# A change to a kernel

A Trainium2 kernel in raw Bass. Each change is traced through the code before it is run; then its result is given, and at the end why.

## The inputs

From the reference program:

~~~python
D_MODEL = 1024
BATCH = 1
SEQ = 2048
DEPTH = 2
DEC_BATCH = 8
DEC_SEQ = 8
PAST_LEN = 8192
PAGE_SIZE = 128
N_EVEN = (DEPTH + 1) // 2
N_ODD = DEPTH // 2
A_WIDTH = D_MODEL // 2
A_HEAD_DIM = 64
A_HEADS = A_WIDTH // A_HEAD_DIM
A_DECAY_RANK = 64
A_ICLR_RANK = 64
A_SHIFT_W = 3 * A_WIDTH + A_DECAY_RANK + A_ICLR_RANK
GN_EPS = 64e-5
B_WIDTH = D_MODEL // 2
CONV_W = 3
EVEN_IN_W = A_SHIFT_W + A_WIDTH + 4 * B_WIDTH
EVEN_MIX_W = A_WIDTH + B_WIDTH
C_GROUPS = ((128, 1), (512, 4), (2048, 16))
N_C_GROUPS = len(C_GROUPS)
C_HEADS = 8
C_HEAD_DIM = 64
C_WIDTH = C_HEADS * C_HEAD_DIM
C_QKV_W = 3 * N_C_GROUPS * C_WIDTH
ODD_IN_W = C_QKV_W + C_WIDTH
ATTN_BLOCK = 128
LN_EPS = 1e-5
DEEPNORM_ALPHA = (2 * DEPTH) ** 0.25
DEEPNORM_BETA = (8 * DEPTH) ** -0.25
kernel_name = 'hybrid_rwkv7_shortconv_dilated_swa_step'
_drawn_inputs = setup_inputs
def setup_inputs(seed: int = 0) -> dict:
    key = jax.random.key(seed)
    ks = jax.random.split(key, 32)
    nrm = lambda k, shape, s: jax.random.normal(k, shape, jnp.float32) * s
    kv_shape = lambda w: (N_ODD, DEC_BATCH, min(w, PAST_LEN), 2, C_HEADS, C_HEAD_DIM)
    return {
        'x_prompt': nrm(ks[0], (BATCH, SEQ, D_MODEL), 1.0),
        'x_sample': nrm(ks[1], (DEC_BATCH, DEC_SEQ, D_MODEL), 1.0),
        'state_rwkv': nrm(ks[2], (N_EVEN, DEC_BATCH, A_HEADS, A_HEAD_DIM, A_HEAD_DIM), 0.1),
        'state_shift': nrm(ks[3], (N_EVEN, DEC_BATCH, A_SHIFT_W), 1.0),
        'state_conv': nrm(ks[4], (N_EVEN, DEC_BATCH, CONV_W - 1, B_WIDTH), 1.0),
        'cache_kv_w128': nrm(ks[5], kv_shape(128), 1.0),
        'cache_kv_w512': nrm(ks[6], kv_shape(512), 1.0),
        'cache_kv_w2048': nrm(ks[7], kv_shape(2048), 1.0),
        'even_w_in': nrm(ks[8], (N_EVEN, D_MODEL, EVEN_IN_W), D_MODEL ** -0.5),
        'even_w_out': nrm(ks[9], (N_EVEN, EVEN_MIX_W, D_MODEL), EVEN_MIX_W ** -0.5 * DEEPNORM_BETA),
        'rwkv_mu': jax.random.uniform(ks[10], (N_EVEN, A_SHIFT_W), jnp.float32),
        'rwkv_w0': -1.0 + nrm(ks[11], (N_EVEN, A_WIDTH), 0.5),
        'rwkv_w2': nrm(ks[12], (N_EVEN, A_DECAY_RANK, A_WIDTH), 0.1),
        'rwkv_a0': nrm(ks[13], (N_EVEN, A_WIDTH), 0.1),
        'rwkv_a2': nrm(ks[14], (N_EVEN, A_ICLR_RANK, A_WIDTH), 0.1),
        'rwkv_k_k': 0.85 + nrm(ks[15], (N_EVEN, A_WIDTH), 0.02),
        'rwkv_k_a': 1.0 + nrm(ks[16], (N_EVEN, A_WIDTH), 0.02),
        'rwkv_r_k': nrm(ks[17], (N_EVEN, A_HEADS, A_HEAD_DIM), 0.1),
        'rwkv_gn_g': 1.0 + nrm(ks[18], (N_EVEN, A_WIDTH), 0.02),
        'rwkv_gn_b': nrm(ks[19], (N_EVEN, A_WIDTH), 0.02),
        'conv_w': nrm(ks[20], (N_EVEN, CONV_W, B_WIDTH), CONV_W ** -0.5),
        'odd_w_in': nrm(ks[21], (N_ODD, D_MODEL, ODD_IN_W), D_MODEL ** -0.5),
        'odd_w_out': nrm(ks[22], (N_ODD, C_WIDTH, D_MODEL), C_WIDTH ** -0.5 * DEEPNORM_BETA),
        'ln_g': 1.0 + nrm(ks[23], (DEPTH, D_MODEL), 0.02),
        'ln_b': nrm(ks[24], (DEPTH, D_MODEL), 0.02),
    }
def setup_inputs(seed=0):
    import zlib
    import numpy as np
    out = dict(_drawn_inputs(seed))
    spreads = {}
    factors = {}
    for name, (base, spread) in spreads.items():
        noise = np.random.default_rng([zlib.crc32(name.encode()), seed]).standard_normal(out[name].shape)
        drawn = base * np.exp(spread * noise) if base else spread * noise
        out[name] = __import__('jax').numpy.asarray(drawn.astype(out[name].dtype))
    for name, factor in factors.items():
        out[name] = (out[name] * factor).astype(out[name].dtype)
    return out
~~~

## The kernel

This version passes the check below. Parts that the changes do not touch are left out, as marked.

~~~python
import concourse.bass as bass
from concourse import mybir
from contextlib import ExitStack
FP32 = mybir.dt.float32
FP32R = mybir.dt.float32r
ALU = mybir.AluOpType
ACT = mybir.ActivationFunctionType
AX = mybir.AxisListType
P = 128
D = 1024
KD = D // P
SEQ = 2048
NPT = SEQ // P
DB, DT = 8, 8
NS = DB * DT
# ... lines 16 to 18 left out
H, HD = 8, 64
AW = H * HD
SHIFT_W = 3 * AW + 2 * HD
EVEN_W = SHIFT_W + AW + 4 * AW
NG = 3
ODD_W = 3 * NG * AW + AW
PAD = 2
R0, K0, V0, L0, ZA0, B0, C0, HH0, ZB0 = 0, AW, 2 * AW, 3 * AW, SHIFT_W, SHIFT_W + AW, SHIFT_W + 2 * AW, \
    SHIFT_W + 3 * AW, SHIFT_W + 4 * AW
SLOTS = 2
def each_tile(eng, body, tail=True):
# ... lines 30 to 34 left out
class Sems(dict):
    def __init__(self, nc, ctx, phase, names, own={}):
        self.nc, self.own = nc, own
        self.update(own)
        for n in names.split():
            self[n] = ctx.enter_context(nc.semaphore(f"{phase}_{n}"))
        ctx.callback(self.clear)
    def clear(self):
        with self.nc.Block() as block:
            @block.sync
            def _(sp):
                for n, sem in self.items():
                    if n not in self.own:
                        sp.sem_clear(sem)
def transpose_in(nc, x_prompt, x_sample, x_high, x_low, ident, p_pad, ps_pad, state_shift, state_conv, sw):
    with ExitStack() as ctx:
# ... lines 51 to 57 left out
        def _(pool):
# ... lines 59 to 65 left out
            for dst, src in ((p_pad[0:PAD, C0:C0 + 2 * AW], zeros[:, 0:2 * AW]), (p_pad[PAD - 1:PAD, 0:SHIFT_W], zeros[0:1, :]),
                             (ps_pad[:, 0:PAD, HH0:HH0 + AW], ones[:]), (ps_pad[:, 0:PAD, C0:HH0], state_conv),
                             (ps_pad[:, PAD - 1, 0:SHIFT_W], state_shift)):
                pool.dma_start(dst, src).then_inc(s["padded"], 16)
            pool.wait_ge(s["padded"], 16 * 5)
        @block.sync
        def _(sp):
            def load(t, b, u):
                sp.wait_ge(s["transposed"], t + 1)
                src = x_prompt[0, bass.ds(t * P, P), :] if u is not PAIRS else x_sample.rearrange("b t d -> (b t) d")
                rows = P if u is not PAIRS else NS
                sp.dma_start(xin[0:rows, b, :], src).then_inc(s[f"x_loaded{b}"], 16)
            each_tile(sp, load)
        @block.tensor
        def _(pe):
            pe.sem_inc(s["transposed"], SLOTS)
            pe.wait_ge(s["ident"], 1)
            def turn(t, b, u):
                rows = P if u is not PAIRS else NS
                pe.wait_ge(s[f"x_loaded{b}"], 16 * (u + 1))
                pe.wait_ge(s["split"], 2 * t + 2)
# ... lines 87 to 95 left out
        def _(dve):
            dve.sem_inc(s["split"], 2 * SLOTS)
            def low(t, b, u):
                for i, (src, high, dst) in enumerate(halves(t, b, P if u is not PAIRS else NS)):
                    dve.wait_ge(s["high"], 2 * t + i + 1)
                    nc.vector.tensor_tensor(dst, src, high.bitcast(FP32), ALU.subtract).then_inc(s["split"], 1)
            each_tile(dve, low)
        @block.scalar
        def _(act):
            def high(t, b, u):
                act.wait_ge(s["transposed"], t + 1 + SLOTS)
                for src, dst, _ in halves(t, b, P if u is not PAIRS else NS):
                    nc.scalar.copy(dst, src).then_inc(s["high"], 1)
            each_tile(act, high)
def project_in(nc, ph, x_high, x_low, w, cw, n_chunks, p_prompt, p_sample, sw, beside=None):
    NB = 4
    PER = NPT // NB
    with ExitStack() as ctx:
# ... lines 114 to 119 left out
        s = Sems(nc, ctx, ph, "one w_high w_split chunk_done tile_done even_out odd_out "
                              "stored0 stored1 stored2 stored3 stored4",
                 {f"w_loaded{b}": sw[f"{ph}_w_loaded{b}"] for b in range(SLOTS)})
        n_even, n_odd = NPT // 2 + 1, NPT // 2
        def each_chunk(eng, body):
            with eng.Fori(0, n_chunks // 2) as i:
# ... lines 126 to 129 left out
        def _(pool):
            def load(c, b, u):
                pool.wait_ge(s["w_split"], c + 1)
                pool.wait_ge(s["chunk_done"], c + 1)
                pool.dma_start(wc[:], w[:, bass.ds(c * cw, cw)].rearrange("(k p) n -> p k n", p=P))\
                    .then_inc(s[f"w_loaded{b}"], 16)
                pool.wait_ge(s[f"w_loaded{b}"], 16 * (u + 1))
                nc.gpsimd.tensor_tensor(w_high[:, b, :, :].rearrange("p k n -> p (k n)"), wc[:].rearrange("p k n -> p (k n)"),
                                        one[:].broadcast_to([P, KD * cw]), ALU.mult).then_inc(s["w_high"], 1)
                pool.wait_ge(s["w_high"], c + 1)
                nc.gpsimd.tensor_tensor(w_low[:, b, :, :], wc[:], w_high[:, b, :, :].bitcast(FP32), ALU.subtract)\
                    .then_inc(s["w_split"], 1)
# ... lines 142 to 144 left out
            each_chunk(pool, load)
        @block.tensor
        def _(pe):
            pe.sem_inc(s["chunk_done"], SLOTS)
            def chunk(c, b, u):
                pe.wait_ge(s["w_split"], c + 2)
                for t in range(NTILE):
                    bank, rows = (t % NB, P) if t < NPT else (NB, NS)
                    if t % 2 == 0:
                        pe.wait_ge(s["even_out"], c * n_even + 1 + (max(t - NB + 2, 0) // 2))
                    else:
                        pe.wait_ge(s["odd_out"], c * n_odd + 1 + (max(t - NB + 1, 0) // 2))
                    for k in range(KD):
                        for i, (x, y) in enumerate(((x_high, w_high), (x_high, w_low), (x_low, w_high))):
                            mm = nc.tensor.matmul(ps[bank][0:rows, 0:cw], x[:, k, t * P:t * P + rows], y[:, b, k, :],
                                                  start=(k == 0 and i == 0), stop=(k == KD - 1 and i == 2))
                    if t < NPT:
                        mm.then_inc(s["tile_done"], 1)
# ... lines 163 to 169 stand in the diff
                    beside(eng, u)
                for t in range(parity, NTILE, 2):
                    bank, rows = (t % NB, P) if t < NPT else (NB, NS)
                    if t < NPT:
                        eng.wait_ge(s["tile_done"], c * NPT + t + 1)
                        eng.wait_ge(s[f"stored{bank}"], 16 * (c * PER + t // NB) + 1)
                    else:
                        eng.wait_ge(s["chunk_done"], c + 1 + SLOTS)
                        eng.wait_ge(s[f"stored{bank}"], 16 * c + 1)
                    copy(stage[0:rows, bank, :], ps[bank][0:rows, 0:cw]).then_inc(out_sem, 1)
# ... lines 180 to 189 stand in the diff
                sp.sem_inc(s[f"stored{b}"], 1)
            def chunk(c, b, u):
                for t in range(NTILE):
                    bank, rows = (t % NB, P) if t < NPT else (NB, NS)
                    if t % 2 == 0:
                        sp.wait_ge(s["even_out"], c * n_even + t // 2 + 2)
                    else:
                        sp.wait_ge(s["odd_out"], c * n_odd + t // 2 + 2)
                    cols = bass.ds(c * cw, cw)
                    dst = p_prompt[t * P:t * P + rows, cols] if t < NPT else p_sample[:, :, cols]
                    sp.dma_start(dst, stage[0:rows, bank, :]).then_inc(s[f"stored{bank}"], 16)
            each_chunk(sp, chunk)
            for b in range(NB):
                sp.wait_ge(s[f"stored{b}"], 16 * n_chunks * PER + 1)
            sp.wait_ge(s[f"stored{NB}"], 16 * n_chunks + 1)
CHUNK = 64
NCH = P // CHUNK
HP = H // 2
# ... lines 208 to 217 left out
    before = same & (i[:, None] < i[None, :])
# ... lines 219 to 225 left out
class Chain:
    def __init__(self, eng, sem, per_tile):
        self.eng, self.sem, self.per_tile = eng, sem, per_tile
    def start(self, t, n=0):
        self.t, self.n = t, n
    def __call__(self, ins):
        self.n += 1
        ins.then_inc(self.sem, 1)
        self.eng.wait_ge(self.sem, self.t * self.per_tile + self.n)
# ... lines 235 to 244 left out
def even_mix(nc, ident, p_pad, ps_pad, consts, state_rwkv, rw, conv_w, y_prompt, y_sample, scan_in, scan_y,
             state_p_out, state_s_out, shift_p_out, shift_s_out, conv_p_out, conv_s_out, sw):
    mu, w0, w2, a0, a2, k_k, k_a, r_k, gn_g, gn_b = rw
    with ExitStack() as ctx:
        def sb(name, shape):
            return ctx.enter_context(nc.sbuf_tensor(f"em_{name}", shape, FP32))
# ... lines 251 to 272 left out
        AM = sb("AM", [P, H, 4, P])
# ... lines 274 to 292 left out
        sa = AM[:, 7, 0, 0:32]
# ... lines 294 to 315 left out
        def walk(eng, step, peeled=1):
# ... lines 317 to 328 left out
        def _(sp):
            row = lambda a: a.rearrange("(o n) -> o n", o=1)
            sp.wait_ge(s["zero"], 2)
            def load(t, b):
                n = rows_of(t)
                for dst, j, lo, hi in ((cur, 0, 0, EVEN_W), (ps, 1, 0, SHIFT_W)):
                    src = (ps_pad[:, PAD - j:PAD - j + DT, lo:hi] if n == NS else p_pad[bass.ds(t * P + PAD - j, P), lo:hi])
                    sp.dma_start(dst[0:n, b, :], src).then_inc(s[f"loaded{b}"], 16)
            def load_ch(t):
                n = rows_of(t)
                for dst, j in ((ch1, 1), (ch2, 2)):
                    src = ps_pad[:, PAD - j:PAD - j + DT, C0:ZB0] if n == NS else p_pad[bass.ds(t * P + PAD - j, P), C0:ZB0]
                    sp.dma_start(dst[0:n, :], src).then_inc(s["ch_loaded"], 16)
            def store(t, b):
                sp.wait_ge(s["gated"], t + 1)
                n = rows_of(t)
                dst = y_sample if n == NS else y_prompt[bass.ds(t * P, P), :]
                sp.dma_start(dst, yout[0:n, b, :]).then_inc(s["stored"], 16)
            load(0, 0)
            load_ch(0)
            for dst, src in ((mu_b[:], row(mu)), *[(par[:, j, :], row(a)) for j, a in
                             enumerate((w0, a0, k_k, k_a, r_k.rearrange("h d -> (h d)"), gn_g, gn_b,
                                        conv_w[0], conv_w[1], conv_w[2]))]):
                sp.dma_start(dst, src.broadcast_to([P, src.shape[1]])).then_inc(s["cst"], 16)
# ... lines 353 to 355 left out
            sp.sem_inc(s["stored"], 32)
# ... lines 357 to 378 left out
            sp.wait_ge(s["stored"], 16 * (NTILE + 2))
            sp.wait_ge(s["state_out"], 16 * STATE_OUTS)
        @block.gpsimd
        def _(pool):
            g = nc.gpsimd
            ch_s, ch_c, ch_f = (Chain(pool, s[f"pool_{c}"], n) for c, n in (("s", 2), ("c", 11), ("f", 2)))
            g.memset(w2a2[:].rearrange("p a n -> p (a n)"), 0.0).then_inc(s["zero"], 1)
            g.memset(ZR[:].rearrange("p a b c d -> p (a b c d)"), 0.0).then_inc(s["zero"], 1)
            g.memset(half[:], -0.5).then_inc(s["half"], 1)
            pool.wait_ge(s["half"], 1)
            pool.wait_ge(s["zero"], 2)
            pool.wait_ge(s["cst"], 16 * CSTS)
            def shift(t, b, u):
# ... lines 392 to 401 left out
                g.tensor_tensor(x[:, 0:V0], x[:, 0:V0], c[:, 0:V0], ALU.add).then_inc(s["shifted"], 1)
# ... lines 403 to 408 left out
            def conv(t, b):
# ... lines 410 to 426 left out
                pool.wait_ge(s["stored"], 16 * (t + 1))
# ... lines 428 to 461 left out
            def step(t, b, u):
# ... lines 463 to 469 left out
                if isinstance(t, int) and t == NPT - 2:
                    pool.dma_start(conv_p_out, u0[P - 2:P, :]).then_inc(s["conv_out"], 16)
                    pool.wait_ge(s["conv_out"], 16)
            walk(pool, step)
            for q in range(DB):
                pool.dma_start(conv_s_out[q], u0[DT * q + DT - 2:DT * q + DT, :]).then_inc(s["conv_s_out"], 16)
# ... lines 476 to 483 left out
            pool.wait_ge(s["conv_s_out"], 16 * DB)
        @block.vector
        def _(dve):
# ... lines 487 to 491 left out
            def prep_k(t, b):
# ... lines 493 to 495 left out
                v.tensor_tensor(kk[0:n], ps[0:n, b, K0:V0], par[0:n, KK, :], ALU.mult).then_inc(s["kk"], 1)
# ... lines 497 to 506 left out
            def prep_kp(t, b):
                n = rows_of(t)
                k, a = ps[0:n, b, K0:V0], wa[0:n, AW:]
                dve.wait_ge(s["tanh"], t + 1)
# ... lines 511 to 516 left out
            def prep_ld(t):
                n = rows_of(t)
                dve.wait_ge(s["tanh"], t + 1)
# ... lines 520 to 914 left out
def project_out(nc, ph, ident, y_prompt, y_sample, width, w, x_prompt, x_sample, ln_g, ln_b, out_prompt, out_sample, xT=None):
    KW = width // P
    HALF = D // 2
    with ExitStack() as ctx:
        def sb(name, shape):
            return ctx.enter_context(nc.sbuf_tensor(f"{ph}_{name}", shape, FP32))
# ... lines 921 to 935 left out
        def _(sp):
# ... lines 937 to 940 left out
            def load_x(t, b, last=False):
                sp.wait_ge(s["stored"], 16 * (t + 1))
# ... lines 943 to 946 left out
            def store(t, b, last=False):
                sp.wait_ge(s["normed"], t + 1)
                dst = out_sample if last else out_prompt[bass.ds(t * P, P), :]
                sp.dma_start(dst, res[0:rows(last), b, :]).then_inc(s["stored"], 16)
            sp.sem_inc(s["stored"], 16 * SLOTS)
# ... lines 952 to 954 left out
            for dst, a in ((g_b, ln_g), (b_b, ln_b)):
                sp.dma_start(dst[:], a.rearrange("(o n) -> o n", o=1).broadcast_to([P, D])).then_inc(s["w"], 16)
# ... lines 957 to 968 left out
            sp.wait_ge(s["stored"], 16 * (NTILE + 2))
# ... lines 970 to 1062 left out
        def _(act):
            def tile(t, b, u, last=False):
# ... lines 1065 to 1067 left out
                for j in range(KW // 4):
                    nc.scalar.copy(yT[:, 4 * j:4 * j + 4, 0:n], bank[j][:].rearrange("p (k t) -> p k t", t=P)[:, :, 0:n])\
                        .then_inc(s[f"yT{j}"], 1)
            def behind(t, b, last=False):
                if xT is not None:
                    act.wait_ge(s["x_T"], t + 1 + SLOTS)
                    for src, high, _ in halves(t, rows(last)):
                        nc.scalar.copy(high, src).then_inc(s["x_high"], 1)
# ... lines 1076 to 1094 left out
SCALE = HD ** -0.5
NEG = -1e30
ST_W = AW + 2 * H
# ... lines 1098 to 1102 left out
def window_attention(nc, ident, p1, mask_in, stats_out, sw, beside):
    VS = 4
    HEADS = ((0, 1), (2, 3), (4, 5), (6, 7))
    with ExitStack() as ctx:
        def sb(name, shape):
            return ctx.enter_context(nc.sbuf_tensor(f"wa_{name}", shape, FP32))
        mask = sb("mask", [P, 2 * P])
        q_in, k_in = sb("q", [P, SLOTS, AW]), sb("k", [P, SLOTS, AW])
        v_in = sb("v", [P, VS, AW])
        qT = sb("qT", [P, SLOTS, 2, HP, P])
        kT = sb("kT", [P, VS, HP, P])
        sm = sb("sm", [P, 2, H, 2 * P])
# ... lines 1115 to 1128 stand in the diff
                for j in range(4):
                    step(n0 + j, j, u, has[j], before if j == 0 else has[j - 1], *rows(j))
            G0, G1, G2 = NPT // 4, 4, 4
            yes, no = True, False
            four(0, 0, lambda j: (j * P, 1), (no, yes, yes, yes), None)
            with eng.Fori(1, G0) as i:
                four(4 * i, i, lambda j: (i * 4 * P + j * P, 1), (yes,) * 4, yes)
            with eng.Fori(0, G1) as i:
                four(4 * i + NPT, i + G0, lambda j: (i + j * 4 * P, 4), (no, yes, yes, yes), yes)
            four(2 * NPT, G0 + G1, lambda j: (j, 16), (no,) * 4, yes)
            with eng.Fori(1, G2 - 1) as i:
# ... lines 1140 to 1142 left out
        def more(n):
            return not (isinstance(n, int) and n == 3 * NPT - 1)
        @block.sync
        def _(sp):
# ... lines 1147 to 1154 left out
            def load(n, j, u, has, before, row, d):
                g = DIL.index(d)
                b = j % 2
                if before is not None:
                    if not isinstance(n, int) or n >= 2:
                        sp.wait_ge(s["k_T"], n - 1)
                for a, c in ((q_in, 0), (k_in, NG * AW)):
                    sp.dma_start(a[:, b, :], rows(p1, j, row, d, c + g * AW, c + (g + 1) * AW)).then_inc(s[f"loadqk{b}"], 16)
                if not isinstance(n, int) or n >= VS:
                    sp.wait_ge(s["values"], n - VS + 2)
                sp.dma_start(v_in[:, j, :], rows(p1, j, row, d, 2 * NG * AW + g * AW, 2 * NG * AW + (g + 1) * AW))\
                    .then_inc(s[f"loadv{j}"], 16)
            walk(sp, load, lambda n: None)
        @block.tensor
        def _(pe):
            mm, tr = nc.tensor.matmul, nc.tensor.transpose
            pe.wait_ge(s["mask"], 16)
            pe.wait_ge(s["zero"], 1)
# ... lines 1173 to 1185 left out
            def scores(n, j, has, before, i):
# ... lines 1187 to 1190 left out
                if before is not None:
                    pe.wait_ge(s["sm"], H * (n - 1) + 2 * i + 2)
# ... lines 1193 to 1197 left out
                m.then_inc(s["scores"], 1)
            def turn_e(n, j, has, i):
                pe.wait_ge(s["ex"], H * n + 2 * i + 2)
# ... lines 1201 to 1219 left out
            def step(n, j, u, has, before, row, d):
# ... lines 1221 to 1225 left out
                for i in range(len(HEADS)):
# ... lines 1227 to 1230 left out
                    scores(n, j, has, before, i)
# ... lines 1232 to 1243 left out
        def copy_qT(eng, copy, n, j, e):
            r = slice(HD * e, HD * e + HD)
            eng.wait_ge(s["q_T"], n + 1)
            copy(qT[r, j % 2, e, :, :].rearrange("p a b -> p (a b)"), b_qk[r]).then_inc(s[f"qT{e}"], 1)
        def copy_eT(eng, copy, n, j, has, i):
            eng.wait_ge(s[f"e_T{i % 2}"], 2 * n + i // 2 + 1)
            if i < 2:
                if not (isinstance(n, int) and n == 0):
                    eng.wait_ge(s["values"], n)
            src = b_e[i % 2][:].rearrange("p (q c t) -> p q c t", q=2, c=2)
            dst = eT[:, i % 2, :, :].rearrange("p q (c t) -> p q c t", c=2)
            lo = 0 if has else 1
            copy(dst[:, :, lo:, :], src[:, :, lo:, :]).then_inc(s[f"eT{i % 2}"], 1)
        @block.vector
        def _(dve):
            v = nc.vector
            dve.wait_ge(s["mask"], 16)
            dve.wait_ge(s["zero"], 1)
# ... lines 1262 to 1264 left out
            def scores(n, j, u, has, i):
                lo = 0 if has else P
                dve.wait_ge(s["scores"], 4 * n + i + 1)
                v.memset(spare[:, i:i + 1], 0.0)
                for q, h in enumerate(HEADS[i]):
                    v.tensor_tensor_reduce(out=sm[:, j % 2, h, lo:], in0=b_s[i][:, q * 2 * P + lo:(q + 1) * 2 * P],
# ... lines 1271 to 1280 stand in the diff
                    copy_kT(0, 0)
                if more(n):
                    copy_qT(dve, v.tensor_copy, n + 1, (j + 1) % 4, 0)
                for i in range(len(HEADS)):
                    if before is not None and i % 2 == 0:
                        copy_eT(dve, v.tensor_copy, n - 1, (j - 1) % 4, before, i)
                    scores(n, j, u, has, i)
# ... lines 1288 to 1292 left out
            walk(dve, step, last)
        @block.scalar
        def _(act):
            a = nc.scalar
            beside(act)
            act.wait_ge(s["zero"], 1)
            def exps(n, j, has, i):
# ... lines 1300 to 1310 stand in the diff
                if more(n):
                    copy_qT(act, a.copy, n + 1, (j + 1) % 4, 1)
                for i in range(len(HEADS)):
                    if before is not None and i % 2:
                        copy_eT(act, a.copy, n - 1, (j - 1) % 4, before, i)
                        if i == 3:
                            copy_out(n - 1, (j - 1) % 4)
                    exps(n, j, has, i)
            def last(n):
                for i in (1, 3):
                    copy_eT(act, a.copy, n - 1, 3, False, i)
                copy_out(n - 1, 3)
            walk(act, step, last)
        @block.gpsimd
        def _(pool):
            nc.gpsimd.memset(qT[:].rearrange("p a b c d -> p (a b c d)"), 0.0).then_inc(s["zero"], 1)
            def store(n, j, u, has, before, row, d):
                g = DIL.index(d)
                pool.wait_ge(s["out"], n + 1)
                if d == 1:
                    dst = stats_out[bass.ds(row, P), g, :]
                elif d == 4:
                    dst = stats_out[j * 4 * P:(j + 1) * 4 * P, g, :].rearrange("(i d) n -> d i n", d=d)
# ... lines 1334 to 1343 stand in the diff
        def sb(name, shape):
            return ctx.enter_context(nc.sbuf_tensor(f"mw_{name}", shape, FP32))
        st = sb("st", [P, SLOTS, NG, ST_W])
        z, tz, zh, gate = sb("z", [P, SLOTS, AW]), sb("tz", [P, AW]), sb("zh", [P, AW]), sb("gate", [P, AW])
        low = sb("low", [P, H])
        w, wd = sb("w", [P, NG, H]), sb("wd", [P, NG, H])
        den = sb("den", [P, H])
        part, o = sb("part", [P, AW]), sb("o", [P, SLOTS, AW])
        s = Sems(nc, ctx, "mw", "loaded0 loaded1 tanh gate diff weights merged gated stored read dve pool")
        block = ctx.enter_context(nc.Block())
        @block.sync
        def _(sp):
            def load(t, b, last=False):
                if last:
                    sp.dma_start(o[0:NS, b, :], o_sample).then_inc(s[f"loaded{b}"], 16)
                    sp.dma_start(z[0:NS, b, :], p1_sample[:, :, Z0:].rearrange("b t n -> (b t) n")).then_inc(s[f"loaded{b}"], 16)
                else:
                    sp.dma_start(st[:, b, :, :], stats[bass.ds(t * P, P), :, :]).then_inc(s[f"loaded{b}"], 16)
                    sp.dma_start(z[:, b, :], p1[bass.ds(t * P, P), Z0:]).then_inc(s[f"loaded{b}"], 16)
            def store(t, b, last=False):
                sp.wait_ge(s["gated"], t + 1)
                if last:
                    sp.dma_start(y_sample, o[0:NS, b, :]).then_inc(s["stored"], 16)
                else:
                    sp.dma_start(y_prompt[bass.ds(t * P, P), :], o[:, b, :]).then_inc(s["stored"], 16)
            sp.sem_inc(s["stored"], 32)
            for b in range(SLOTS):
# ... lines 1371 to 1378 stand in the diff
            store(NPT - 1, 1)
            store(NPT, 0, last=True)
            sp.wait_ge(s["stored"], 16 * (NTILE + 2))
        @block.scalar
        def _(act):
            def gate_in(t, b, u):
                n = NS if u is PAIRS else P
# ... lines 1386 to 1388 left out
                nc.scalar.activation(tz[0:n], z[0:n, b, :], ACT.Tanh, scale=0.5).then_inc(s["tanh"], 1)
            def tile(t, b, u):
                gate_in(t, b, u)
                act.wait_ge(s["diff"], t + 1)
                nc.scalar.activation(w[:], w[:], ACT.Exp, scale=-1.0).then_inc(s["weights"], 1)
# ... lines 1394 to 1396 left out
        def _(dve):
            v = nc.vector
            ch = Chain(dve, s["dve"], 10)
            def tile(t, b, u):
# ... lines 1401 to 1413 left out
                dve.wait_ge(s["stored"], 16 * (t + 1))
                for g in range(NG):
                    dst = part if g else o[:, b, :]
                    m = v.tensor_tensor(heads(dst if not g else part[:]), heads(x[:, g, 0:AW]), over(w[:, g, :], HD), ALU.mult)
                    if g < 2:
                        ch(m)
                    else:
                        m.then_inc(s["read"], 1)
                        dve.wait_ge(s["read"], t + 1)
# ... lines 1423 to 1429 left out
        def _(pool):
# ... lines 1431 to 1433 left out
            def tile(t, b, u):
# ... lines 1435 to 1437 left out
                pool.wait_ge(s["tanh"], t + 1)
# ... lines 1439 to 1464 left out
def sample_attention(nc, ident, p1s, caches, old_mask, new_mask, own_in, o_out):
    R = H * DT
# ... lines 1467 to 1469 left out
    COLS = NQ * QW + NEW_W
    N_OLD = 13
    with ExitStack() as ctx:
        def sb(name, shape):
            return ctx.enter_context(nc.sbuf_tensor(f"sa_{name}", shape, FP32))
# ... lines 1475 to 1482 left out
        nm = sb("nm", [R, SLOTS, NEW_W])
        sm, ex = sb("sm", [R, COLS]), sb("ex", [R, COLS])
        mx, neg, den, rden = sb("mx", [R, 4]), sb("neg", [R, 1]), sb("den", [R, 1]), sb("rden", [R, 1])
        spare = sb("spare", [R, 1])
        ET = sb("ET", [P, 16, R])
        own = sb("own", [P, AW + DT])
# ... lines 1489 to 1495 stand in the diff
        def walk(eng, step, finish):
            step(0, 0, 0)
            step(1, 1, 0)
            with eng.Fori(1, DB // 2) as i:
                for slot in range(2):
                    step(2 * i + slot, slot, i)
            finish()
        def first(b):
            return isinstance(b, int) and b == 0
        @block.sync
        def _(sp):
# ... lines 1507 to 1510 left out
            sp.wait_ge(s["zero"], 3)
# ... lines 1512 to 1520 left out
            def load(b, slot, u):
                for (lo, hi), src in zip(((0, 4), (4, 12), (12, 13)), rows(b, 0)):
                    sp.dma_start(K[:, slot, lo:hi, :], src).then_inc(s[f"K{slot}"], 16)
                sp.dma_start(nm[:, slot, :], new_mask[bass.ds(b, 1), :, :].rearrange("o r n -> (o r) n")).then_inc(s[f"nm{slot}"], 16)
            def load_v(b, slot):
                for (lo, hi), src in zip(((0, 4), (4, 12), (12, 13)), rows(b, 1)):
                    sp.dma_start(V[:, slot, lo:hi, :], src).then_inc(s[f"V{slot}"], 16)
            sp.wait_ge(s["q_done"], 2 * NG)
# ... lines 1529 to 1531 left out
            for b in range(2):
                load(b, b, 0)
                load_v(b, b)
            with sp.Fori(0, DB // 2 - 1) as i:
                for slot in range(2):
                    sp.wait_ge(s["zero"], 3)
                    sp.wait_ge(s["sm"], 4 * (2 * i + slot + 1))
                    load(2 * i + slot + 2, slot, i + 1)
# ... lines 1540 to 1542 left out
        def _(pool):
            nc.gpsimd.memset(Qall[:].rearrange("p a b -> p (a b)"), 0.0).then_inc(s["zero"], 1)
            nc.gpsimd.memset(Vn[:].rearrange("p a b -> p (a b)"), 0.0).then_inc(s["zero"], 1)
            nc.gpsimd.memset(ET[:].rearrange("p a b -> p (a b)"), 0.0).then_inc(s["zero"], 1)
            pool.wait_ge(s["zero"], 3)
            def own(b, slot, u):
                pool.wait_ge(s["scores"], 4 * b + 1)
                nc.gpsimd.tensor_copy(Q[:].rearrange("p g h r -> p (g h r)"),
                                      Qall[:, bass.ds(b, 1), :].rearrange("p o n -> p (o n)")).then_inc(s["q_copied"], 1)
            pool.wait_ge(s["q_done"], 2 * NG)
# ... lines 1553 to 1556 left out
        def _(pe):
            mm, tr = nc.tensor.matmul, nc.tensor.transpose
            pe.wait_ge(s["in"], 16 * (2 * NG + 2))
            for g in range(NG):
                for p in range(HP):
                    m = tr(bank[g][:, p * NS:(p + 1) * NS], kqn[:, g, p * P:(p + 1) * P], ident[0:NS, 0:NS])
                m.then_inc(s["q_T"], 1)
            pe.wait_ge(s["in"], 16 * (3 * NG + 2))
            for g in range(NG):
                for p in range(HP):
                    m = tr(bank[4 + g][:, p * NS:(p + 1) * NS], kqn[:, g, p * P:(p + 1) * P], ident[0:NS, 0:NS])
                m.then_inc(s["kn_T"], 1)
            pe.wait_ge(s["q_done"], 2 * NG)
            pe.wait_ge(s["kn_done"], NG)
            pe.sem_inc(s["scores"], 1)
            def turn_e(b, half):
                pe.wait_ge(s["zero"], 3)
# ... lines 1574 to 1593 left out
            def select(b):
                pe.wait_ge(s["zero"], 3)
# ... lines 1596 to 1603 left out
            def sequence(b, slot, u):
                pe.wait_ge(s[f"K{slot}"], 48 * (u + 1))
                pe.wait_ge(s["q_copied"], b + 1)
                def score(q):
                    g = 1 if q == 0 else 2 if q < NQ else 0
                    pe.wait_ge(s["kt0"], 4 * b + q + 2)
                    pe.wait_ge(s["kt1"], 4 * b + q + 2)
                    width = QW if q < NQ else P
                    o = bank[4 + q % 2]
                    if q >= 2:
                        pe.wait_ge(s["sm"], 4 * b + q - 1)
                    elif not first(b):
                        pe.wait_ge(s["sm"], 4 * b)
# ... lines 1617 to 1625 left out
                    m.then_inc(s["scores"], 1)
                for q in range(NQ + 1):
                    n = 4 if q < NQ else 1
                    pe.wait_ge(s["kt0"], 4 * b + q + 1)
                    pe.wait_ge(s["kt1"], 4 * b + q + 1)
# ... lines 1631 to 1633 left out
                    m.then_inc(s["K_T"] if q < NQ else s["k_read"], 1)
# ... lines 1635 to 1639 left out
                if not first(b):
                    pe.wait_ge(s["sm"], 4 * b + 3)
                    values(b - 1, 1 - slot, u if slot else u - 1)
            walk(pe, sequence, finish)
        def copy_kt(eng, copy, b, j):
            for q in range(NQ + 1):
                width = QW if q < NQ else P
                if q < NQ:
                    eng.wait_ge(s["K_T"], NQ * b + q + 1)
                else:
                    eng.wait_ge(s["k_read"], b + 1)
                eng.wait_ge(s["scores"], 4 * b + q + 1)
# ... lines 1652 to 1656 left out
        def _(dve):
            v = nc.vector
            dve.wait_ge(s["zero"], 3)
            dve.wait_ge(s["in"], 16 * (2 * NG + 2))
            for g in range(NG):
                dve.wait_ge(s["q_T"], g + 1)
                for e in range(2):
                    for p in range(HP):
                        h = 2 * p + e
                        dst = Qall[HD * e:HD * e + HD].rearrange("p b (g h r) -> p g h b r", g=NG, h=HP)[:, g, p, :, h * DT:(h + 1) * DT]
                        m = v.tensor_copy(dst, bank[g][HD * e:HD * e + HD, p * NS:(p + 1) * NS].rearrange("p (b t) -> p b t", t=DT))
                    m.then_inc(s["q_done"], 1)
            dve.sem_inc(s["kt0"], 1)
            def weights(b):
                dve.wait_ge(s["ex"], b + 1)
                v.reciprocal(rden[:], den[:]).then_inc(s["rden"], 1)
                dve.wait_ge(s["rden"], b + 1)
                v.tensor_scalar(ex[:], ex[:], rden[:], None, ALU.mult).then_inc(s["scaled"], 1)
# ... lines 1675 to 1682 left out
            def out(b, slot, u):
                dve.wait_ge(s["selected"], b + 1)
                dve.wait_ge(s[f"stored{slot}"], 16 * (u + 1))
                v.tensor_copy(y[:, slot, :], bank[7][0:DT, :]).then_inc(s["out"], 1)
            def sequence(b, slot, u):
                copies = copy_kt(dve, v.tensor_copy, b, 0)
                for q in range(NQ + 1):
# ... lines 1690 to 1694 left out
                    dve.wait_ge(s["scores"], 4 * b + q + 2)
# ... lines 1696 to 1700 left out
                    v.tensor_tensor_reduce(out=sm[:, q * QW:q * QW + width], in0=bank[4 + q % 2][0:R, 0:width], in1=mask,
                                           scale=SCALE, scalar=NEG, op0=ALU.add, op1=ALU.max,
                                           accum_out=mx[:, q:q + 1]).then_inc(s["sm"], 1)
                    if q == 0 and not (isinstance(b, int) and b < 2):
                        out(b - 2, slot, u - 1)
                dve.wait_ge(s["sm"], 4 * b + 4)
                v.tensor_reduce(neg[:], mx[:], AX.X, ALU.max, negate=True).then_inc(s["max"], 1)
# ... lines 1708 to 1717 left out
        def _(act):
            a = nc.scalar
            for g in range(NG):
                act.wait_ge(s["kn_T"], g + 1)
                a.copy(KnT[:, g, :, :].rearrange("p h r -> p (h r)"), bank[4 + g][:, 0:HP * NS]).then_inc(s["kn_done"], 1)
            act.sem_inc(s["kt1"], 1)
            act.wait_ge(s["zero"], 3)
            def copy_e(b):
# ... lines 1726 to 1729 left out
                a.copy(ET[0:NS, 13:16, :].rearrange("p a b -> p (a b)"), bank[7][0:NS, 5 * R:]).then_inc(s["e1"], 1)
            def sequence(b, slot, u):
                for q in copy_kt(act, a.copy, b, 1):
                    if q == 1 and not (isinstance(b, int) and b < 2):
# ... lines 1734 to 1737 left out
                a.activation(ex[:], sm[:], ACT.Exp, bias=neg[:], scale=1.0, accum_out=den[:]).then_inc(s["ex"], 1)
            def store(b, slot):
                act.wait_ge(s["out"], b + 1)
                act.dma_start(o_out[bass.ds(b * DT, DT), :], y[:, slot, :]).then_inc(s[f"stored{slot}"], 16)
# ... lines 1742 to 1745 left out
            for slot in range(SLOTS):
                act.sem_inc(s[f"stored{slot}"], 16)
            walk(act, sequence, finish)
            for slot in range(SLOTS):
                act.wait_ge(s[f"stored{slot}"], 16 * (1 + DB // 2))
ARGS = ("x_prompt x_sample state_rwkv state_shift state_conv cache_kv_w128 cache_kv_w512 cache_kv_w2048 "
        "even_w_in even_w_out rwkv_mu rwkv_w0 rwkv_w2 rwkv_a0 rwkv_a2 rwkv_k_k rwkv_k_a rwkv_r_k rwkv_gn_g "
        "rwkv_gn_b conv_w odd_w_in odd_w_out ln_g ln_b").split()
# ... lines 1754 to 1763 left out
def decoder_step(nc, a, o, c):
# ... lines 1765 to 1770 left out
    stats, o1s = scratch("stats", SEQ, NG, ST_W), scratch("o1s", NS, AW)
    y1, y1s = scratch("y1", SEQ, AW), scratch("y1s", NS, AW)
    caches = [a[f"cache_kv_w{w}"][0] for w in WINDOWS]
    kv_s = [o[f"kv{w}_sample"][0] for w in WINDOWS]
    kv_p = [o[f"kv{w}_prompt"][0, 0] for w in WINDOWS]
    PIECES = 8
# ... lines 1777 to 1783 stand in the diff
                rows = (w - DT) // PIECES
                lo = piece * rows
                eng.dma_start(out[:, bass.ds(lo, rows)].rearrange("b r k h d -> b r (k h d)"),
                                  cache[:, bass.ds(lo + DT, rows)].rearrange("b r k h d -> b r (k h d)"))\
                       .then_inc(kv_stored, 16)
        def new_keys(eng):
            for g, w in enumerate(WINDOWS):
                for kv in range(2):
                    cols = slice(((1 + kv) * NG + g) * AW, ((1 + kv) * NG + g + 1) * AW)
                    eng.dma_start(kv_p[g][:, kv].rearrange("r h d -> r (h d)"), p1[SEQ - w:, cols]).then_inc(kv_stored, 16)
                    eng.dma_start(kv_s[g][:, w - DT:, kv].rearrange("b r h d -> b r (h d)"), p1s[:, :, cols])\
                       .then_inc(kv_stored, 16)
        KV_STORES = NG * PIECES + 4 * NG
        with nc.sbuf_tensor("x_high", [P, KD, NTOK], FP32R) as x_high, nc.sbuf_tensor("x_low", [P, KD, NTOK], FP32R) as x_low:
            transpose_in(nc, a["x_prompt"], a["x_sample"], x_high, x_low, ident, p_pad, ps_pad, a["state_shift"][0], a["state_conv"][0], sw)
            project_in(nc, "ei", x_high, x_low, a["even_w_in"][0], EVEN_W // 16, 16, p_pad[PAD:], ps_pad[:, PAD:], sw, shift_caches)
        rw = [a[f"rwkv_{n}"][0] for n in "mu w0 w2 a0 a2 k_k k_a r_k gn_g gn_b".split()]
        even_mix(nc, ident, p_pad, ps_pad, c["rwkv"], a["state_rwkv"][0], rw, a["conv_w"][0], y0, y0s, scan_in, scan_y,
                 o["rwkv_prompt"][0, 0], o["rwkv_sample"][0], o["shift_prompt"][0], o["shift_sample"][0],
                 o["conv_prompt"][0, 0], o["conv_sample"][0], sw)
        with nc.sbuf_tensor("x1_high", [P, KD, NTOK], FP32R) as x1_high, nc.sbuf_tensor("x1_low", [P, KD, NTOK], FP32R) as x1_low:
            project_out(nc, "eo", ident, y0, y0s, EVEN_MIX, a["even_w_out"][0], a["x_prompt"][0],
                        a["x_sample"].rearrange("b t d -> (b t) d"), a["ln_g"][0], a["ln_b"][0], x1, x1s, (x1_high, x1_low))
            project_in(nc, "oi", x1_high, x1_low, a["odd_w_in"][0], ODD_W // 16, 16, p1, p1s, sw)
        window_attention(nc, ident, p1, c["window"], stats, sw, new_keys)
# ... lines 1809 to 1832 left out
~~~

## The check

Each version is built for the chip and then run in the instruction-level simulator with its race detector on. The run must end, and the outputs must be finite and agree with the reference within bounds. A version can fail by a data race, a semaphore race, a deadlock, NaN or inf, wrong values, a read of memory that it has not written, or a refusal by the build. The simulator fills memory that was never written with NaN and refuses most reads of bytes that still belong to an earlier tile. The race detector takes semaphore waits and drains, with what follows from them, as order. Queue order serves between TensorE's matmuls and transposes, except in the row-tile case below; on another engine it does not order a compute instruction's write after an earlier compute instruction's read, whatever the distance. It also counts as data races, when nothing orders them, two engines on one PSUM bank and 32-partition quadrant, reads included; two matmuls from different row tiles of one tiling mode into one bank and quadrant; and two Pool instructions in which different Q7 cores both read or both write the same 16 partitions, the cores being counted from each operand's start partition. A wait on an engine's compute instruction covers its earlier compute instructions. Most reads of SBUF or PSUM bytes last written under another tensor's name are refused, padding included.

## Change 1, to the kernel above

~~~diff
--- before.py
+++ after.py
@@ -163,7 +163,7 @@
                     else:
                         mm.then_inc(s["chunk_done"], 1)
             each_chunk(pe, chunk)
-        def copy_out(eng, copy, parity, n_mine, out_sem):
+        def copy_out(eng, copy, parity, out_sem):
             eng.sem_inc(out_sem, 1)
             def chunk(c, b, u):
                 if parity and b == 0 and beside:
@@ -180,10 +180,10 @@
             each_chunk(eng, chunk)
         @block.vector
         def _(dve):
-            copy_out(dve, nc.vector.tensor_copy, 0, n_even, s["even_out"])
+            copy_out(dve, nc.vector.tensor_copy, 0, s["even_out"])
         @block.scalar
         def _(act):
-            copy_out(act, nc.scalar.copy, 1, n_odd, s["odd_out"])
+            copy_out(act, nc.scalar.copy, 1, s["odd_out"])
         @block.sync
         def _(sp):
             for b in range(NB + 1):
@@ -1115,14 +1115,14 @@
         ex = sb("ex", [P, 2, H, 2 * P])
         mx, spare = sb("mx", [P, H]), sb("spare", [P, len(HEADS)])
         eT = sb("eT", [P, 2, 2, 2 * P])
-        out = sb("out", [P, SLOTS, ST_W])
+        out = sb("out", [P, VS, ST_W])
         b_qk = ctx.enter_context(nc.psum_tensor("wa_qk", [P, 512], FP32))
         b_o = ctx.enter_context(nc.psum_tensor("wa_o", [P, 512], FP32))
         b_s = [ctx.enter_context(nc.psum_tensor(f"wa_s{i}", [P, 512], FP32)) for i in range(4)]
         b_e = [ctx.enter_context(nc.psum_tensor(f"wa_e{i}", [P, 512], FP32)) for i in range(2)]
         s = Sems(nc, ctx, "wa", "mask zero q_T k_T qT0 qT1 kT scores sm negmax ex e_T0 e_T1 eT0 eT1 values out "
                                 "dve act loadqk0 loadqk1 loadv0 loadv1 loadv2 loadv3",
-                 {f"stored{b}": sw[f"out_stored{b}"] for b in range(SLOTS)})
+                 {f"stored{b}": sw[f"out_stored{b}"] for b in range(VS)})
         block = ctx.enter_context(nc.Block())
         def walk(eng, step, last):
             def four(n0, u, rows, has, before):
@@ -1271,10 +1271,10 @@
                                            in1=mask[:, lo:], scale=SCALE, scalar=NEG, op0=ALU.add, op1=ALU.max,
                                            accum_out=mx[:, h:h + 1]).then_inc(s["sm"], 1)
                 dve.wait_ge(s["sm"], H * n + 2 * i + 2)
-                if i == 0 and (not isinstance(n, int) or n >= 2):
-                    dve.wait_ge(s[f"stored{j % 2}"], 16 * (2 * u + j // 2))
+                if i == 0 and (not isinstance(n, int) or n >= VS):
+                    dve.wait_ge(s[f"stored{j}"], 16 * u)
                 h = HEADS[i][0]
-                v.tensor_scalar(out[:, j % 2, AW + h:AW + h + 2], mx[:, h:h + 2], -1.0, None, ALU.mult).then_inc(s["negmax"], 1)
+                v.tensor_scalar(out[:, j, AW + h:AW + h + 2], mx[:, h:h + 2], -1.0, None, ALU.mult).then_inc(s["negmax"], 1)
             def step(n, j, u, has, before, row, d):
                 if before is None:
                     copy_qT(dve, v.tensor_copy, 0, 0, 0)
@@ -1300,11 +1300,11 @@
                 lo = 0 if has else P
                 act.wait_ge(s["negmax"], 4 * n + i + 1)
                 for h in HEADS[i]:
-                    a.activation(ex[:, j % 2, h, lo:], sm[:, j % 2, h, lo:], ACT.Exp, bias=out[:, j % 2, AW + h:AW + h + 1],
-                                 scale=1.0, accum_out=out[:, j % 2, AW + H + h:AW + H + h + 1]).then_inc(s["ex"], 1)
+                    a.activation(ex[:, j % 2, h, lo:], sm[:, j % 2, h, lo:], ACT.Exp, bias=out[:, j, AW + h:AW + h + 1],
+                                 scale=1.0, accum_out=out[:, j, AW + H + h:AW + H + h + 1]).then_inc(s["ex"], 1)
             def copy_out(n, j):
                 act.wait_ge(s["values"], n + 1)
-                a.copy(out[:, j % 2, 0:AW], b_o[:]).then_inc(s["out"], 1)
+                a.copy(out[:, j, 0:AW], b_o[:]).then_inc(s["out"], 1)
             def step(n, j, u, has, before, row, d):
                 if before is None:
                     copy_qT(act, a.copy, 0, 0, 1)
@@ -1334,10 +1334,10 @@
                     dst = dst[bass.ds(row - j * 4 * P, 1)].rearrange("o i n -> (o i) n")
                 else:
                     dst = stats_out[:, g, :].rearrange("(i d) n -> d i n", d=d)[bass.ds(row, 1)].rearrange("o i n -> (o i) n")
-                pool.dma_start(dst, out[:, j % 2, :]).then_inc(s[f"stored{j % 2}"], 16)
+                pool.dma_start(dst, out[:, j, :]).then_inc(s[f"stored{j}"], 16)
             walk(pool, store, lambda n: None)
-            for b in range(2):
-                pool.wait_ge(s[f"stored{b}"], 16 * 3 * NPT // 2)
+            for b in range(VS):
+                pool.wait_ge(s[f"stored{b}"], 16 * 3 * NPT // VS)
 def merge_windows(nc, stats, p1, p1_sample, o_sample, y_prompt, y_sample):
     Z0 = C_QKV
     with ExitStack() as ctx:
@@ -1371,8 +1371,12 @@
                 load(b, b)
             with sp.Fori(0, PAIRS - 1) as i:
                 for b in range(SLOTS):
+                    sp.wait_ge(s["read"], 2 * i + b + 1)
+                    sp.wait_ge(s["tanh"], 2 * i + b + 1)
+                    load(2 * i + b + SLOTS, b)
+                    sp.wait_ge(s["stored"], 16 * (2 * i + b + 2))
                     store(2 * i + b, b)
-                    load(2 * i + b + SLOTS, b)
+            sp.wait_ge(s["stored"], 16 * NPT)
             store(NPT - 2, 0)
             sp.wait_ge(s["stored"], 16 * (NPT - 1 + 2))
             load(NPT, 0, last=True)
@@ -1489,7 +1493,7 @@
         prod = sb("prod", [P, AW])
         y = sb("y", [DT, SLOTS, AW])
         bank = [ctx.enter_context(nc.psum_tensor(f"sa_b{i}", [P, 512], FP32)) for i in range(8)]
-        s = Sems(nc, ctx, "sa", "in zero q_T q_done kn_T kn_done ready K0 K1 V0 V1 nm0 nm1 K_T kt0 kt1 q_copied scores sm "
+        s = Sems(nc, ctx, "sa", "in zero q_T q_done kn_T kn_done K0 K1 V0 V1 nm0 nm1 K_T kt0 kt1 q_copied scores sm "
                                 "max ex rden scaled e_T e0 e1 masked selected out stored0 stored1 act values k_read")
         block = ctx.enter_context(nc.Block())
         c0, c1, c2 = caches
@@ -1777,7 +1781,8 @@
     with ExitStack() as ctx:
         ident = ctx.enter_context(nc.sbuf_tensor("ident", [P, P], FP32))
         sw = {n: ctx.enter_context(nc.semaphore(n)) for n in
-              "padded ei_w_loaded0 ei_w_loaded1 oi_w_loaded0 oi_w_loaded1 conv_out conv_s_out out_stored0 out_stored1".split()}
+              "padded ei_w_loaded0 ei_w_loaded1 oi_w_loaded0 oi_w_loaded1 conv_out conv_s_out "
+              "out_stored0 out_stored1 out_stored2 out_stored3".split()}
         kv_stored = ctx.enter_context(nc.semaphore("kv_stored"))
         def shift_caches(eng, piece):
             for w, cache, out in zip(WINDOWS, caches, kv_s):
~~~

### Trace

1. The diff in order:
   - `copy_out` in `project_in` loses its parameter `n_mine`, and both calls drop the argument.
   - `out` in `window_attention` grows from SLOTS=2 to VS=4 slots.
   - The semaphores `stored0..3` now come from `sw`.
   - The DVE wait becomes `stored{j}` ≥ 16*u for n ≥ 4, and the `negmax` write goes to slot j.
   - ACT's bias, accumulator and copy move to slot j.
   - The Pool store reads slot j, and the final waits cover four semaphores.
   - `merge_windows` on SP now loads tile t+2 before storing tile t, with new waits on `read`, `tanh` and `stored`.
   - `sample_attention` drops the name `ready`.
   - `sw` gains `out_stored2` and `out_stored3`.

2. Does `copy_out` still use `n_mine`? The printed body waits on `c * NPT + t + 1`, `stored{bank}` and `chunk_done`, and increments `out_sem`. The few lines between hunks also show `beside(eng, u)` and the loops. The SP side uses the closure names `n_even` and `n_odd`. No printed use of `n_mine` remains.

3. Space for `out`: ST_W = 512+16 = 528, so 2112 bytes a slot and 4224 bytes more. The phase's large buffers are q and k 8 KiB together, v 8, qT 8, kT 8, sm 16, ex 16, eT 4 and `out` about 8.3 KiB. That is far below 208 KiB, and the `x1_high`/`x1_low` scope has ended before `window_attention`.

4. Counts of `stored{j}`. The first group (n=0..3, u=0) has no wait, and its slots are fresh. Group u=1 (n=4..7) waits for 16 on `stored{j}`, which is the store of n=j. At n=16 the expression is 16*4, u=4, so 64, and slot 0 has had stores n=0,4,8,12, which is four. At n=32, `four(2 * NPT, G0 + G1, ...)` gives u=8, so 128, after eight stores. The last group has u=11 and waits for 176. The final wait is `16 * 3 * NPT // VS` = 768//4 = 192, twelve stores per slot. These agree.

5. Can different increments meet one of these waits? The store of slot j for group u is issued after `out` ≥ n+1. That needs ACT's copy, which follows `negmax` of step n, which follows the DVE's wait on the previous store of j. So one DMA at a time is in flight per semaphore, and a full 16 is needed. The two new semaphores are created once in `sw`, are excluded from `clear` as `own`, and nothing printed uses them before this phase.

6. Is every access to slot j ordered? The DVE waits at i == 0, before its first `negmax` write. ACT writes the accumulator columns after `negmax` ≥ 4n+i+1, so after that wait. The copy of step n is called at step n+1 as `copy_out(n - 1, (j - 1) % 4)`: for j=0 this is slot 3, the slot of the preceding step, and the tail call `copy_out(n - 1, 3)` names slot 3 too. The Pool store waits for `out` ≥ n+1, which covers ACT's earlier writes and, through `negmax`, the DVE's. The partition ranges and dtypes are unchanged. This part holds together.

7. `merge_windows`, progress of the loop. The SP first adds 32 to `stored` and loads tiles 0 and 1. At t=0 it waits for `read` ≥ 1. The DVE needs `stored` ≥ 16 before it writes `o`, and 32 is there. Then `tanh` ≥ 1, the load of tile 2, `stored` ≥ 32, and the store of 0 after `gated` ≥ 1. At t=7 the DVE needs `stored` ≥ 128 = 32+16*6, so stores 0..5. The SP has issued 0..6, so it moves. At t=13 it loads tile 15. Then `stored` ≥ 16*NPT = 256 = 32+16*14 asks for stores 0..13, all issued. The store of 14 follows, then 272, then the load of the sample tile. No cycle appears.

8. `stored` as one semaphore for all stores. Before store t the SP waits for 16*(t+2) = 32+16*t, so stores 0..t-1 have finished and only one store is in flight. The DVE's 16*(t+1) then means stores 0..t-2, which include the previous use of slot b by tile t-2. The order of increments is unambiguous.

9. Does `read` cover every read of `st[:, b]`? Its increment sits on the g=2 multiply, the last read of `x[:, g, 0:AW]`. A wait on it covers earlier DVE instructions. The statistic columns are read in lines 1401 to 1413, which are left out. A chain of ten fits two minima, the denominator work, the scaling, two multiplies and one addition, which places the statistic reads before the multiplies. ACT's Exp works on `w`, not on `st`.

10. Does `tanh` cover every read of `z[:, b]`? Formerly `gated` ≥ t+1 stood before the load and covered all engines. Now `read` and `tanh` alone do. ACT's Tanh reads `z` and increments `tanh`. The buffer `zh` must also be filled from `z`, and its writer is in the left-out lines: ACT's 1386 to 1388, or Pool's 1435 to 1437 or after. If ACT fills it in front of the Tanh, the wait covers it. If Pool reads `z`, neither `tanh` nor `read` waits for Pool of the same tile, and the load would race with it. ACT's three missing lines fit a wait on `loaded`, a wait on `gate` for reuse of `tz`, and the write of `zh`. The printed lines show no Pool read of `z`, so the suspicion stays open but unproved.

11. `loaded{b}` for the reload: ACT has met its wait before `tanh`, and the DVE before `read`. The next pair of DMAs therefore cannot satisfy either's earlier wait. For the sample tile, `load(NPT, 0, last=True)` follows the store of 14, whose `gated` ≥ 15 covers all use of `z` slot 0, and `stored` ≥ 272 frees `o` slot 0.

12. The name `ready`: no printed line of `sample_attention` waits on or increments it. The left-out lines cannot be checked, but the removal reads as the deletion of an unused name.

13. Weighing: the four-slot `out` is consistent in index, count and order, and the merge loop advances. The riskiest new access is the early load into `z[:, b, :]` and `st[:, b]`, closed by `sp.wait_ge(s["tanh"], 2 * i + b + 1)` and `sp.wait_ge(s["read"], 2 * i + b + 1)`, provided that `zh` is written by ACT. Should Pool read `z`, a data race would come first. The forecast is a pass, with that reservation.

Verdict before the run: it passes the check (chance of passing: 69 in 100).

### Result

The version passed the check.

## Why change 1 passed

A near version failed with a semaphore race:

~~~text
SemaphoreRace: DVE (I-15203) waits for semaphore $177 mw_stored >= 256, which can be met by SP (I-15050) (incremented it to 256) and also by SP (I-15054) (incremented it to 272): on hardware the wait may pass after either.
~~~

From that version to this one:

~~~diff
--- before.py
+++ after.py
@@ -1377,4 +1377,5 @@
                     sp.wait_ge(s["stored"], 16 * (2 * i + b + 2))
                     store(2 * i + b, b)
+            sp.wait_ge(s["stored"], 16 * NPT)
             store(NPT - 2, 0)
             sp.wait_ge(s["stored"], 16 * (NPT - 1 + 2))
~~~

The place most easily broken is the hand-over from SP's loop in `merge_windows` to the peeled stores. All stores increment the single semaphore `stored`, primed with 32. The DVE waits for `16 * (t + 1)` before it writes `o[:, b, :]`. For tile 15 that is 256 = 32 + 16*14, which must mean stores 0 to 13, since tile 13 used slot 1.

The loop's last trip waits for 240, which is stores 0 to 12, and then issues store 13. In this version `sp.wait_ge(s["stored"], 16 * NPT)` waits for 256 before `store(NPT - 2, 0)`, so store 13 has landed before store 14 is issued.

The near version lacks only that line. Stores 13 and 14 can then be in flight together. This matches the message: the DVE's `mw_stored >= 256` can be met by the SP increment to 256 or the one to 272. The two instructions are likely stores 13 and 14.

The deciding rule, that a wait must not be satisfiable by an increment that it does not count and that is ordered neither after the wait nor after the increments it counts, comes from the message and the check. The Trainium skill's DMA page supports it: two DMAs in flight on one semaphore can satisfy a wait early. On a chip the near version could let the DVE overwrite slot 1 while store 13 still reads it (not run).

The trace in hindsight. The forecast was right. Step 8 decided it, with the counts of step 7: before store 14 the SP has waited for 256, so the DVE's wait has one meaning. Neither step says what the line between loop and tail prevents, and step 13 names the early loads as the riskiest access instead.

Step 8 is false in "only one store is in flight": `store(NPT, 0, last=True)` follows `store(NPT - 1, 1)` with no `stored` wait between, so up to two can be in flight. The printed wait after them, 304 = 32 + 16*17, needs both.

Steps 9, 10 and 12 rested on left-out lines, and step 9's chain of ten was a guess. The pass settles for the checker that the early loads do not race and that `ready` was unused.

To carry over. When several DMA stores share one semaphore and a loop is reordered, check the peeled stores after the loop too: if another engine waits on a count between two stores, the earlier store must have landed, or that wait must have passed, before the later one is issued.
